# A change to a kernel

A Trainium2 kernel in raw Bass. Each change is traced through the code before it is run; then its result is given, and at the end why.

## The inputs

From the reference program:

~~~python
D_MODEL = 1024
BATCH = 1
SEQ = 512
DEPTH = 1
CTX_LEN = 256
GRID_W = 64
EPS = 1e-6
NEG_INF = -1e30
GDN_HEADS = 4
GDN_DK = 128
GDN_DV = 128
GDN_QKV = GDN_HEADS * (2 * GDN_DK + GDN_DV)
GDN_WIDTH = GDN_HEADS * GDN_DV
SHORT_CONV = 5
CHUNK = 64
ATT_HEADS = 8
ATT_KV_HEADS = 2
ATT_GROUP = ATT_HEADS // ATT_KV_HEADS
ATT_HD = 64
ATT_WIDTH = ATT_HEADS * ATT_HD
ATT_KV_WIDTH = ATT_KV_HEADS * ATT_HD
WINDOW = 128
ATT_BLOCK = 128
ROPE_BASE = 10000.0
AXIS_DIM = ATT_HD // 2
STATE_SIZES = (GDN_QKV, 2 * GDN_HEADS, 2 * GDN_HEADS, ATT_KV_WIDTH, ATT_KV_WIDTH)
REST_SIZES = (GDN_WIDTH, ATT_WIDTH, ATT_WIDTH, D_MODEL, D_MODEL)
N_STATE = GDN_QKV + 4 * GDN_HEADS + 2 * ATT_KV_WIDTH
N_IN = N_STATE + GDN_WIDTH + 2 * ATT_WIDTH + 2 * D_MODEL
DEPTH_2 = 2
PLE_DIM = 256
D_MIX = D_MODEL
MLA_HEADS = 8
MLA_NOPE = 64
MLA_ROPE = 32
MLA_V = 64
Q_LORA = 256
KV_LORA = 128
DIL_HEADS = 8
DIL_HEAD_DIM = 64
DIL_CONFIGS = ((128, 1), (512, 4), (2048, 16))
D_FF = 2816
NEG = -1e30
def setup_inputs(seed=0):
    out = dict(first_inputs(seed))
    for name, value in second_inputs(seed + 1).items():
        if name != "x":
            out[name + "_2"] = value
    return out
def setup_inputs(seed=0):
    import zlib
    import numpy as np
    out = dict(_drawn_inputs(seed))
    spreads = {}
    factors = {'ctx': 2.717,
     'norm_w': 8.0,
     'b_mod': 5.661,
     'a_log': 2.91,
     'gdn_norm_w': 26.702,
     'q_norm_w': 8.0,
     'k_norm_w': 8.0,
     'sink': 8.0,
     'q_norm_2': 58.76,
     'kv_norm_2': 29.912,
     'group_out_norm_2': 26.24,
     'norm_gains_2': 5.724}
    for name, (base, spread) in spreads.items():
        noise = np.random.default_rng([zlib.crc32(name.encode()), seed]).standard_normal(out[name].shape)
        drawn = base * np.exp(spread * noise) if base else spread * noise
        out[name] = jnp.asarray(drawn.astype(out[name].dtype))
    for name, factor in factors.items():
        out[name] = (out[name] * factor).astype(out[name].dtype)
    return out
~~~

## The kernel

This version passes the check below. Parts that the changes do not touch are left out, as marked.

~~~python
import itertools
import math
from contextlib import ExitStack, contextmanager
import concourse.bass as bass
import numpy as np
from concourse import mybir
F32 = mybir.dt.float32
F32R = mybir.dt.float32r
I32 = mybir.dt.int32
ALU = mybir.AluOpType
ACT = mybir.ActivationFunctionType
AX = mybir.AxisListType.X
P = 128
D = 1024
KD = D // P
SEQ = 512
# ... lines 17 to 20 left out
HEADS = 4
# ... lines 22 to 30 left out
D_FF = 2816
FT = D_FF // P
NORMS = 8
HD = 64
GK = 8
RAW = 4
HALF = SEQ // 2
SMALL = {}
def _small(*fields):
    at = 0
# ... lines 41 to 56 left out
        self.sem, self.base = sem, base
    def __call__(self, n):
        return self.sem, self.base + n
class Room:
    UNIT = SEQ * 4
    def __init__(self, kit, unit):
        self.kit, self.at = kit, kit.space + unit * self.UNIT
    def __call__(self, name, shape, dtype=F32):
        self.kit.placed += 1
        tensor = self.kit.nc.alloc_sbuf_tensor_at(f"{name}_at{self.kit.placed}", shape, dtype, offset=self.at)
        self.at += -(-4 * math.prod(shape[1:]) // 64) * 64
        return tensor
class Kit:
    SEMS = 39
    def __init__(self, nc, ctx, dram):
        self.nc, self.ctx, self.dram = nc, ctx, dram
        self.stage_no = 0
        self.granule = 0
        self.placed = 0
        self.counted = {}
        self.residual = ctx.enter_context(nc.sbuf_tensor("residual", [P, KD, SEQ], F32))
        self.sets = [[ctx.enter_context(nc.semaphore(f"set{s}_{i}")) for i in range(self.SEMS)] for s in range(2)]
        self.w_landed = [ctx.enter_context(nc.semaphore(f"w_landed{i}")) for i in range(RAW)]
        self.w_hi_ready = ctx.enter_context(nc.semaphore("w_hi_ready"))
        self.w_split = ctx.enter_context(nc.semaphore("w_split"))
        self.w_used = ctx.enter_context(nc.semaphore("w_used"))
        sb = lambda n, s, d=F32: ctx.enter_context(nc.sbuf_tensor(n, s, d))
        self.w_raw = sb("w_raw", [P, RAW, GK * P])
# ... lines 85 to 87 left out
        self.banks = [self.pairs[i // 2][:, i % 2 * 512:i % 2 * 512 + 512] for i in range(8)]
        self.eps = sb("eps", [P, 7])
        self.gain, self.shift, self.gate = sb("gain", [P, KD, 2]), sb("shift", [P, KD, 2]), sb("gate", [P, KD])
        self.table_stored = ctx.enter_context(nc.semaphore("table_stored"))
        self.rope_table = nc.dram_tensor("rope_table", (P, 4, SEQ), F32, kind="Internal").ap()
    def par(self, name, a=0, b=None):
        at, width = SMALL[name]
        return self.small[:, at + a:at + (width if b is None else b)]
    def square(self, name):
# ... lines 97 to 103 stand in the diff
    def take(self, granules):
        self.granule += granules
        return self.granule - granules
    def split_ring(self, slots, sb):
        self.split = slots
        self.w_hi = sb("w_hi", [P, slots, GK, P], F32R)
        self.w_lo = sb("w_lo", [P, slots, GK, P], F32R)
    def w_fetch(self, eng, g):
        if g >= N_GRANULES:
            return
        if g >= RAW:
            eng.wait_ge(self.w_split, g - RAW + 1)
        slot = g % RAW
        eng.dma_start(self.w_raw[:, slot], self.dram["weights"][g]).then_inc(self.w_landed[slot], 16)
    def w_make_hi(self, eng, g):
        if g >= N_GRANULES:
            return
        slot = g % RAW
        eng.wait_ge(self.w_landed[slot], (g - slot) * (16 // RAW) + 16)
        if g >= self.split:
            eng.wait_ge(self.w_used, g - self.split + 1)
        eng.activation(self.w_hi[:, g % self.split].rearrange("p k n -> p (k n)"), self.w_raw[:, slot],
                       ACT.Copy).then_inc(self.w_hi_ready, 1)
    def w_make_lo(self, eng, g):
        if g >= N_GRANULES:
            return
        eng.wait_ge(self.w_hi_ready, g + 1)
        eng.tensor_tensor(self.w_lo[:, g % self.split].rearrange("p k n -> p (k n)"), self.w_raw[:, g % RAW],
                          self.w_hi[:, g % self.split].rearrange("p k n -> p (k n)").bitcast(F32),
                          ALU.subtract).then_inc(self.w_split, 1)
    def w_hi_half(self, eng, g, part):
        slot, c = g % RAW, slice(part * GK * P // 2, (part + 1) * GK * P // 2)
# ... lines 136 to 138 left out
        last = eng.activation(self.w_hi[:, g % self.split].rearrange("p k n -> p (k n)")[:, c], self.w_raw[:, slot, c], ACT.Copy)
        if part:
            last.then_inc(self.w_hi_ready, 1)
    def w_lo_half(self, eng, g, part):
# ... lines 143 to 145 left out
        last = eng.tensor_tensor(self.w_lo[:, g % self.split].rearrange("p k n -> p (k n)")[:, c], self.w_raw[:, g % RAW, c],
                                 self.w_hi[:, g % self.split].rearrange("p k n -> p (k n)")[:, c].bitcast(F32), ALU.subtract)
        if part:
            last.then_inc(self.w_split, 1)
    def w_pass(self, eng, g):
        eng.wait_ge(self.w_used, g + 1)
        eng.sem_inc(self.w_hi_ready, 1)
        eng.sem_inc(self.w_split, 1)
# ... lines 154 to 156 left out
    def w_wide(self, g, part):
        s = g % self.split
        return [x[:, s, 4 * part:4 * part + 4].rearrange("p k n -> p (k n)") for x in (self.w_hi, self.w_lo)]
@contextmanager
def stage(kit):
    n = kit.stage_no
    kit.stage_no += 1
    mine, other = kit.sets[n % 2], kit.sets[1 - n % 2]
    free = iter(mine)
    with ExitStack() as ctx:
        if n:
# ... lines 168 to 178 stand in the diff
                  start=True, stop=True)
class Normed:
    def __init__(self, kit, sem, buf, src, tiles, gain, rstd, hi, lo, shift=None, offset=None):
        self.buf, self.src, self.tiles, self.gain, self.rstd, self.offset = buf, src, tiles, gain, rstd, offset
        self.hi, self.lo, self.shift = hi, lo, shift
        self.scaled, self.rounded, self.rested = sem("scaled"), sem("rounded"), sem("rested")
    def dve_part(self, dve, first=0, last=None, behind=None):
        last = self.tiles if last is None else last
        def rest(t):
            dve.wait_ge(self.rounded, t + 1)
            if self.shift is None:
                dve.tensor_tensor(self.lo(t), self.buf[:, t % 2], self.hi(t).bitcast(F32),
                                  ALU.subtract).then_inc(self.rested, 1)
            else:
                dve.scalar_tensor_tensor(self.lo(t), self.buf[:, t % 2], self.shift(t), self.hi(t).bitcast(F32), ALU.add,
                                         ALU.subtract).then_inc(self.rested, 1)
# ... lines 195 to 211 left out
        last = self.tiles if last is None else last
# ... lines 213 to 218 left out
def cols(half):
    return slice(half * HALF, (half + 1) * HALF)
class Entry:
# ... lines 222 to 227 left out
        self.kit, self.g0, self.gain, self.delta_gain, self.leave = kit, g0, gain, delta_gain, leave
        self.partial = kit.exit_work[:, 0]
        self.hi, self.lo = kit.h
# ... lines 231 to 235 left out
        self.squared, self.summed = kit.mark("squared", n), kit.mark("summed", n // 4)
        self.part_copied, self.folded = kit.mark("part_copied", 2), kit.mark("folded", 2)
        self.rooted, self.rstd_ready = kit.mark("rooted", 2), kit.mark("rstd_ready", 2)
    def dve_tiles(self, dve, makes, inverse_at):
        kit, x = self.kit, self.kit.residual
        def scale(n):
# ... lines 242 to 250 left out
        def rest(n):
            c, t = cols(n // KD), n % KD
            dve.wait_ge(*self.rounded(n + 1))
            dve.scalar_tensor_tensor(self.lo[:, t, c], x[:, t, c], self.gain(t), self.hi[:, t, c].bitcast(F32), ALU.mult,
                                     ALU.subtract).then_inc(self.h_ready.sem, 1)
# ... lines 256 to 282 left out
    def act_root(self, act, half):
        act.wait_ge(*self.folded(half + 1))
        act.activation(self.kit.rstd[:, cols(half)], self.kit.banks[self.SUM_BANK[half]][:, HALF:], ACT.Sqrt,
                       scale=1.0 / (32 * D), bias=self.kit.eps[:, 0:1]).then_inc(self.rooted.sem, 1)
# ... lines 287 to 289 left out
    def pe_sums(self, pe, batch):
        half, second = divmod(batch, 2)
# ... lines 292 to 301 left out
        kit, (half, t) = self.kit, divmod(n, KD)
# ... lines 303 to 307 left out
        last = matmul3(pe, kit.banks[self.FIRST_BANKS[m]][:, c], kit.w_tile(self.g0 + m, t),
                       (self.hi[:, t, c], self.lo[:, t, c]), t == 0, t == KD - 1)
# ... lines 310 to 329 left out
        kit, leave = self.kit, self.leave
# ... lines 331 to 340 left out
        for half in range(2):
# ... lines 342 to 361 left out
        kit, leave = self.kit, self.leave
# ... lines 363 to 373 left out
class Exit:
# ... lines 375 to 377 left out
        self.kit, self.factor, self.ends, self.full = kit, factor, ends, KD - len(ends)
# ... lines 379 to 389 left out
        for t, src, ready in self.ends:
# ... lines 391 to 393 left out
    def act_root(self, act, half):
        act.wait_ge(*self.out_summed(half + 1))
        act.activation(self.kit.rstd[:, cols(half)], self.kit.banks[self.SUM_BANK][:, cols(half)], ACT.Sqrt,
                       scale=1.0 / (D * self.factor ** 2),
# ... lines 398 to 427 left out
    at = (layer * NORMS + norm) * KD
# ... lines 429 to 431 left out
        self.kit, self.delta_gain, self.leave = kit, delta_gain, leave
# ... lines 433 to 436 left out
        for half in range(2):
# ... lines 438 to 446 left out
        for half in range(2):
# ... lines 448 to 455 left out
        kit, x = self.kit, self.kit.residual
        for half in range(2):
# ... lines 458 to 500 left out
def beside_gemm(eng, make, g0, k_tiles, tiles, body, beside_first=None, beside_second=None):
# ... lines 502 to 522 left out
        self.kit, self.pos_int, self.pos, self.ang, self.turns, self.half = kit, pos_int, pos, ang, turns, half
# ... lines 524 to 536 left out
        kit, step, n = self.kit, self.step, 0
# ... lines 538 to 575 left out
def spread_columns(kit, pe, columns, blocks, bank=1):
    for b in range(blocks):
        last = pe.matmul(kit.banks[bank][:, b * P:(b + 1) * P], columns[:, b:b + 1].to_broadcast([P, P]),
                         kit.square("ident"), start=True, stop=True)
# ... lines 580 to 582 left out
        self.kit, self.src, self.width, self.blocks, self.bank = kit, src, width, width // P, bank
        self.total, self.sq, self.root, self.columns, self.out = total, sq, root, columns, out
        self.loaded, self.squared, self.added, self.summed, self.rooted, self.inverted, self.spread, self.copied = (
            sem(f"{name}_{n}") for n in ("loaded", "squared", "added", "summed", "rooted", "inverted", "spread", "copied"))
# ... lines 587 to 623 left out
        self.kit, self.g0, self.parts, self.bank, self.rows, self.pair = kit, g0, parts, bank, rows, turned_pair
# ... lines 625 to 627 left out
        kit, g = self.kit, self.g0 + n
        slot = g % RAW
# ... lines 630 to 655 left out
def opening(kit, ctx_in, rstd_x, rstd_ctx, rstd_columns, spare, scaled_x):
    g0 = kit.take(16)
    q, k, v, qb, zb = spare
    with ExitStack() as ctx:
        sb = lambda n, s, d=F32: ctx.enter_context(kit.nc.sbuf_tensor(n, s, d))
        rows, mod = sb("mod_rows", [P, 2, 256]), sb("mod", [P, 2, KD, 2])
# ... lines 662 to 667 left out
            of_ctx = Scales(kit, sem, "ctx", ctx_in, CTX, v[:, 0, 0:CTX], (v[:, 1, 0:CTX], v[:, 2, 0:CTX]), roots[:, 1],
                            ctx_columns, rstd_ctx, 6)
# ... lines 670 to 749 left out
    nc, g0 = kit.nc, kit.granule
# ... lines 751 to 863 left out
def heads_and_gates(kit, h, raw, tokens, heads, tables, loads, gate_cols, g):
# ... lines 865 to 870 left out
    g0 = kit.take(TILES + KD)
# ... lines 872 to 879 left out
    ROWS = (4, 12, 8)
# ... lines 881 to 885 left out
        a, mag, e, u, ln_u, less, zero, u_inv, pos, decay, rest = (sb(n, [P, 48]) for n in (
            "a", "mag", "e", "u", "ln_u", "less", "zero", "u_inv", "pos", "decay", "rest"))
        rate, rows, mod = sb("rate", [P, 8]), sb("mod_rows", [P, 1, 256]), sb("mod_out", [P, 1, KD, 2])
# ... lines 889 to 1234 left out
    n, ahead, lag = len(items), 2, 1
# ... lines 1236 to 1247 left out
                                                               sem("summed"), sem("inverted"), sem("stored"))
# ... lines 1249 to 1366 left out
def delta_inverse(kit, q, k, gate_cols, levels, inverse, attend, q_dec):
    beta, big_g = gate_cols[0], gate_cols[1]
    nc = kit.nc
    H, STEPS = 64, LEVELS - 1
    with ExitStack() as ctx:
        sb = lambda n, s: ctx.enter_context(nc.sbuf_tensor("inv_" + n, s, F32))
# ... lines 1373 to 1382 left out
        upper, under = slice(0, H), slice(H, P)
# ... lines 1384 to 1648 left out
def delta_scan(kit, k, k_tok, v_tok, gate_cols, inverse, attend, q_dec, o):
    beta, _, _, beta_exp_g, exp_rest, exp_last = gate_cols
    order = ((4, 5, 0, 1, 2, 3), (5, 4, 3, 2, 1, 0))
    with ExitStack() as ctx:
        sb = lambda n, s: ctx.enter_context(kit.nc.sbuf_tensor("scan_" + n, s, F32))
# ... lines 1654 to 1780 left out
def closing(kit, o, yb, rstd_columns):
    GATES, RING, OUT = 20, 6, KD
    PAIRS = (3, 1, 2, 0)
    g0 = kit.take(GATES + KD + OUT)
    g1 = g0 + GATES
    g2 = g1 + KD
    with ExitStack() as ctx:
        sb = lambda n, s, d=F32: ctx.enter_context(kit.nc.sbuf_tensor(n, s, d))
# ... lines 1789 to 1795 left out
        with stage(kit) as (block, sem):
            drained, spread = sem("drained"), sem("spread")
            squared, summed, rooted, inverted = sem("squared"), sem("summed"), sem("rooted"), sem("inverted")
            scaled, a_ready, a_rounded, a_rested = sem("scaled"), sem("a_ready"), sem("a_rounded"), sem("a_rested")
# ... lines 1800 to 1803 left out
            normed = normed_h(kit, sem, h_buf, kit.residual, SEQ, 0, rstd_bank, h_hi, h_lo, 0)
# ... lines 1805 to 1966 left out
def first_block(kit):
    nc = kit.nc
    dram = kit.dram
    with ExitStack() as outer:
# ... lines 1971 to 1974 left out
        with ExitStack() as state:
            sb = lambda n, s, d=F32: state.enter_context(nc.sbuf_tensor(n, s, d))
# ... lines 1977 to 1981 left out
            with ExitStack() as attn:
# ... lines 1983 to 1989 left out
                with ExitStack() as proj:
# ... lines 1991 to 2002 left out
                    with ExitStack() as early:
                        ctx_lo = early.enter_context(nc.sbuf_tensor("ctx_lo", [P, KD, CTX], F32R))
                        h_x, h_ctx = (h_hi, h_lo), (ctx_hi, ctx_lo)
                        def normed(sem):
                            return (shifted_h(kit, sem, x_buf, scaled_x, 0, *h_x),
                                    normed_h(kit, sem, ctx_buf, ctx_in, CTX, 1, rstd_ctx, *h_ctx, 0))
# ... lines 2009 to 2037 left out
def shifted_h(kit, sem, buf, scaled, who, h_hi, h_lo):
    return Normed(kit, sem, buf, scaled, KD, lambda t: kit.gain[:, t, who:who + 1], None, lambda t: h_hi[:, t],
                  lambda t: h_lo[:, t], offset=lambda t: kit.shift[:, t, who:who + 1])
def normed_h(kit, sem, buf, src, width, who, rstd, h_hi, h_lo, at):
    return Normed(kit, sem, buf, lambda t: src[:, t], KD, lambda t: kit.gain[:, t, who:who + 1], lambda t: rstd[:, 0:width],
                  lambda t: h_hi[:, t, at:at + width], lambda t: h_lo[:, t, at:at + width],
                  lambda t: kit.shift[:, t, who:who + 1])
class Ffn:
# ... lines 2046 to 2076 stand in the diff
            for which in range(f == 1, 2):
                g = self.g0 + 2 * f + which
                pe.wait_ge(kit.w_split, g + 1)
                for k in range(KD):
                    last = matmul3(pe, kit.banks[self.BANKS[f % 3][which]][:, :], kit.w_tile(g, k), (hi[:, k], lo[:, k]),
# ... lines 2082 to 2088 stand in the diff
                pe.wait_ge(*self.out_stored(t - 3))
            for k in range(FT):
                if t == 0 and k == FT - 1:
                    pe.wait_ge(*self.a_rested(FT))
                g = self.g1 + 3 * t + k // GK
                if k % GK == 0:
                    pe.wait_ge(kit.w_split, g + 1)
                last = matmul3(pe, kit.banks[self.DOWN_BANKS[t % 4]][:, :], kit.w_tile(g, k % GK), (a_hi[:, k], a_lo[:, k]), k == 0,
                               k == FT - 1)
# ... lines 2098 to 2100 left out
        for half in range(2):
            for k in range(FT):
                if half == 0 and k % GK == 0:
                    pe.wait_ge(kit.w_split, g + k // GK + 1)
                last = matmul3(pe, self.last_half(half), kit.w_tile(g + k // GK, k % GK),
                               (a_hi[:, k, cols(half)], a_lo[:, k, cols(half)]), k == 0, k == FT - 1)
                if half == 1 and (k % GK == GK - 1 or k == FT - 1):
                    last.then_inc(kit.w_used, 1)
                if half == 1 and k == 4:
# ... lines 2110 to 2142 stand in the diff
        def rest(f):
            dve.wait_ge(*self.a_rounded(f + 1))
            dve.tensor_tensor(a_lo[:, f], self.a[:, f % 2], a_hi[:, f].bitcast(F32),
                              ALU.subtract).then_inc(self.a_rested.sem, 1)
        def drain(f, which, dst, scaled):
# ... lines 2148 to 2155 stand in the diff
                self.entry.dve_rstd(dve, 1)
                dve.wait_ge(*self.entry.rstd_ready(2))
            if f >= 2:
                dve.wait_ge(*self.a_ready(f - 1))
# ... lines 2160 to 2174 stand in the diff
                kit.w_make_lo(dve, g1 + n)
            dve.wait_ge(kit.w_used, g1 + 3 * (t + 1))
            dve.tensor_copy(kit.delta[:, t], kit.banks[self.DOWN_BANKS[t % 4]][:, :]).then_inc(self.out_stored.sem, 1)
        kit.w_make_lo(dve, g1 + 3 * KD)
class Mixer:
# ... lines 2180 to 2189 left out
    def __init__(self, kit, layer, delta_gain, leave, b):
        self.kit, self.layer, self.b, self.made, self.leave = kit, layer, b, leave.makes, leave
        self.g0, self.u0, self.v0, self.o0 = kit.take(self.TILES), kit.take(3), kit.take(4), kit.take(KD)
        self.entry = Entry(kit, self.g0, gains(kit, layer, 2), delta_gain, leave)
        mark = kit.mark
        self.loaded, self.ones_set = mark("loaded", 32), mark("ones_set", 2)
        self.drained, self.columns_turned, self.columns_ready = mark("in_drained", 12), mark("columns_turned", 1), mark("columns_ready", 1)
# ... lines 2197 to 2211 left out
        self.out_stored, self.half_done = mark("out_stored", self.full), mark("half_done", 2)
# ... lines 2213 to 2230 left out
    def rope_job(self, r):
# ... lines 2232 to 2234 left out
        if r < 5:
            raw = self.kit.delta[:, 2 * (r - 1)]
# ... lines 2237 to 2242 left out
    def swap(self, sp, r):
        src, _, rows, _, ready = self.rope_job(r)
# ... lines 2245 to 2248 left out
        for at in range(*(HD, HD + 32, rows) if r == 0 else (0, P, rows)):
# ... lines 2250 to 2262 left out
        kit, b = self.kit, self.b
# ... lines 2264 to 2275 left out
    def pool(self, pool):
        kit, b = self.kit, self.b
# ... lines 2278 to 2281 left out
        for r in range(self.ROPES):
            src, _, _, table, ready = self.rope_job(r)
# ... lines 2284 to 2295 left out
    def pe(self, pe):
        kit, b, h = self.kit, self.b, self.kit.h
        g0, u0, v0, o0 = self.g0, self.u0, self.v0, self.o0
# ... lines 2299 to 2327 left out
        for j in range(self.UPS):
# ... lines 2329 to 2344 left out
            if j in (2, 3):
                src, _, _, _, ready = self.rope_job(j + 4)
# ... lines 2347 to 2410 left out
        hi, lo = h
# ... lines 2412 to 2451 left out
        for half in range(2):
# ... lines 2453 to 2464 left out
        kit, b, g0, o0 = self.kit, self.b, self.g0, self.o0
        hi, _ = kit.h
# ... lines 2467 to 2530 left out
        done = 0
# ... lines 2532 to 2564 left out
        kit, b, g0, o0 = self.kit, self.b, self.g0, self.o0
        hi, lo = kit.h
# ... lines 2567 to 2693 left out
class GatedExit(Exit):
# ... lines 2695 to 2697 left out
        super().__init__(kit, 1, [(t, lambda half, t=t: kit.delta[:, t, cols(half)], lambda half, t=t: ple.gated(
            t + 1 + 2 * half)) for t in (KD - 2, KD - 1)])
# ... lines 2700 to 2706 left out
    def act_root(self, act, half):
# ... lines 2708 to 2710 left out
        act.activation(self.root_columns(half), self.kit.banks[self.SUM_BANK][:, 2 * half:2 * half + 2], ACT.Sqrt,
                       scale=1.0 / D, bias=self.kit.eps[:, 0:1]).then_inc(self.out_rooted.sem, 1)
# ... lines 2713 to 2743 left out
class Ple:
    EMB_BANKS = (0, 1, 4, 7)
    BANKS = {0: 0, 1: 1, 2: 7, 3: 3, 4: 0, 5: 1}
    def __init__(self, kit, layer, delta_gain, before, emb, sig):
        self.kit, self.before, self.e0, self.emb, self.sig = kit, before, kit.take(3), emb, sig
        self.g0, self.full = kit.take(KD), KD - 2
        self.entry = Entry(kit, self.g0, gains(kit, layer, 6), delta_gain, before.exit)
# ... lines 2751 to 2753 left out
        self.half_done = kit.mark("half_done", 2)
# ... lines 2755 to 2762 left out
        kit, (hi, lo), e0, g0 = self.kit, self.kit.h, self.e0, self.g0
# ... lines 2764 to 2896 left out
    def dve(self, dve):
# ... lines 2898 to 2901 left out
        def multiply(t):
            dve.wait_ge(*self.sig_ready(t + 1))
            dve.tensor_tensor(kit.delta[:, t], self.emb[:, t], self.sig[:, t % 2], ALU.mult).then_inc(self.gated.sem, 1)
# ... lines 2905 to 2922 left out
DELTA_UNIT, RSTD_UNIT, H_UNIT, RING_UNIT, EXIT_UNIT, WORK_UNIT, ARENA_UNIT = 0, 8, 9, 25, 41, 44, 48
SPACE_UNITS = 92
def layer_buffers(kit):
    kit.delta = Room(kit, DELTA_UNIT)("delta", [P, KD, SEQ])
    kit.rstd = Room(kit, RSTD_UNIT)("rstd", [P, SEQ])
    room = Room(kit, H_UNIT)
    kit.h = room("h_hi", [P, KD, SEQ], F32R), room("h_lo", [P, KD, SEQ], F32R)
# ... lines 2930 to 2935 stand in the diff
    def place(unit, *tensors):
        room = Room(kit, unit)
        for name, shape, *dtype in tensors:
            b[name] = room(name, shape, *dtype)
    place(ARENA_UNIT, ("emb", [P, KD, SEQ]), ("sig", [P, 2, SEQ]))
    place(ARENA_UNIT, ("kd", [P, 4, SEQ]), ("mask", [P, 2, 512]), ("qh", [P, 8, SEQ]), ("kh", [P, 8, SEQ]),
# ... lines 2942 to 2951 left out
def program(nc, dram):
    with ExitStack() as ctx:
        kit = Kit(nc, ctx, dram)
        with ExitStack() as first:
            sb = lambda n, s, d=F32: first.enter_context(nc.sbuf_tensor(n, s, d))
            kit.split_ring(4, sb)
            kit.c_wide = sb("c_wide", [P, KD, 32])
            first_block(kit)
        with ExitStack() as layers:
# ... lines 2961 to 2966 stand in the diff
            for layer in range(LAYERS):
                leave = sublayers[-1].exit if sublayers else None
                sublayers.append(Ffn(kit, layer, 0, gains(kit, layer - 1, 7) if leave else None, leave))
                sublayers.append(Mixer(kit, layer, gains(kit, layer, 1), sublayers[-1].exit, b))
                sublayers.append(Ffn(kit, layer, 1, gains(kit, layer, 3), sublayers[-1].exit))
# ... lines 2972 to 2980 left out
def pack_weights(x):
    parts = []
# ... lines 2983 to 3042 left out
    def cols(v):
        return np.moveaxis(v.reshape(*v.shape[:-1], -1, P), -1, 0)
# ... lines 3045 to 3111 left out
~~~

## The check

Each version is built for the chip and then run in the instruction-level simulator with its race detector on. The run must end, and the outputs must be finite and agree with the reference within bounds. A version can fail by a data race, a semaphore race, a deadlock, NaN or inf, wrong values, a read of memory that it has not written, or a refusal by the build. The simulator fills memory that was never written with NaN and refuses most reads of bytes that still belong to an earlier tile. The race detector takes semaphore waits and drains, with what follows from them, as order. Queue order serves between TensorE's matmuls and transposes, except in the row-tile case below; on another engine it does not order a compute instruction's write after an earlier compute instruction's read, whatever the distance. It also counts as data races, when nothing orders them, two engines on one PSUM bank and 32-partition quadrant, reads included; two matmuls from different row tiles of one tiling mode into one bank and quadrant; and two Pool instructions in which different Q7 cores both read or both write the same 16 partitions, the cores being counted from each operand's start partition. A wait on an engine's compute instruction covers its earlier compute instructions. Most reads of SBUF or PSUM bytes last written under another tensor's name are refused, padding included.

## Change 1, to the kernel above

~~~diff
--- before.py
+++ after.py
@@ -97,7 +97,8 @@
         return self.squares[:, SQUARES.index(name), :]
     def mark(self, name, total):
         if name not in self.counted:
-            self.counted[name] = [self.ctx.enter_context(self.nc.semaphore("of_" + name)), 0]
+            sem = next(self.stage_sems, None)
+            self.counted[name] = [sem if sem is not None else self.ctx.enter_context(self.nc.semaphore("of_" + name)), 0]
         entry = self.counted[name]
         entry[1] += total
         return Mark(entry[0], entry[1] - total)
@@ -168,11 +169,11 @@
             kit.nc.gpsimd.sem_clear(range(other[0].num, other[-1].num + 1))
         st = ctx.enter_context(kit.nc.Block(no_gpsimd_drain=True))
         yield st, lambda _name: next(free)
-def matmul3(pe, out, stationary, moving, start, stop):
+def matmul3(pe, out, stationary, moving, start, stop, reopened=False):
     (sh, sl), (mh, ml) = stationary, moving
-    pe.matmul(out, sh, mh, start=start, stop=False)
-    pe.matmul(out, sh, ml, start=False, stop=False)
-    return pe.matmul(out, sl, mh, start=False, stop=stop)
+    pe.matmul(out, sh, mh, start=start, stop=False, skip_group_check=reopened)
+    pe.matmul(out, sh, ml, start=False, stop=False, skip_group_check=reopened)
+    return pe.matmul(out, sl, mh, start=False, stop=stop, skip_group_check=reopened)
 def idle_products(kit, pe, bank, count):
     for _ in range(count):
         pe.matmul(kit.banks[bank][:, 0:HALF], kit.square("ones"), kit.squares[:, 0:2, :].rearrange("p a n -> p (a n)"),
@@ -2046,31 +2047,145 @@
     GRANULES, UP = 2 * FT + 3 * KD, 2 * FT
     BANKS = ((0, 1), (7, 4), (3, 6))
     DOWN_BANKS = (5, 7, 4, 2)
+    FAST = 4
+    PAIRS = FT - FAST
+    ORDER = ("under_left", "gate_0", "all_but_right", "under", "gate_1", "up_1", "all")
+    SUM_ORDER = ("under_left", "under", "all_but_right", "all")
+    FORM, MOVING = len(ORDER), ("across", "second", "first_rest", "low_0", "corner", "high_0", "high_1")
+    MOVING_OF = ("second", "low_0", "first_rest", "across", "high_0", "corner", "high_1")
+    P7, P1, P6, P5, P2, P4, P3 = range(7)
     def __init__(self, kit, layer, which, delta_gain, leave):
         self.kit, self.g0 = kit, kit.take(self.GRANULES)
-        self.g1 = self.g0 + self.UP
+        self.g1, self.gf = self.g0 + self.UP, self.g0 + 2 * self.FAST
         self.made = leave.makes if leave else 0
         self.entry = Entry(kit, self.g0, gains(kit, layer, 4 * which), delta_gain, leave)
-        self.gate_scaled, self.up_scaled, self.gate_silu, self.a_ready, self.a_rounded, self.a_rested = (
-            kit.mark(n, FT) for n in ("gate_scaled", "up_scaled", "gate_silu", "a_ready", "a_rounded", "a_rested"))
+        mark = kit.mark
+        self.gate_scaled, self.up_scaled, self.gate_silu = (mark(n, self.FAST) for n in ("gate_scaled", "up_scaled", "gate_silu"))
+        self.a_ready, self.a_rounded, self.a_rested = (mark(n, FT) for n in ("a_ready", "a_rounded", "a_rested"))
+        self.normed, self.mixed_dve, self.mixed_pool = mark("normed", KD), mark("mixed_dve", 2), mark("mixed_pool", 2)
+        self.moving_rounded, self.moving_rested = mark("moving_rounded", 7), mark("moving_rested", 7)
+        self.left_free, self.summed = mark("left_free", 1), mark("form_summed", 4 * self.PAIRS)
+        self.form_hi, self.form_lo, self.form_used = (mark(n, self.FORM * self.PAIRS) for n in ("form_hi", "form_lo", "form_used"))
+        self.first_copied, self.left_silu, self.right_silu = (mark(n, self.PAIRS) for n in (
+            "first_copied", "left_silu", "right_silu"))
+        self.combined = mark("combined", 5 * self.PAIRS)
         self.entry.idle = 10 if which == 0 else 0
-        self.out_stored, self.half_done = kit.mark("out_stored", KD - 1), kit.mark("half_done", 1)
+        self.out_stored, self.half_done = mark("out_stored", KD - 1), mark("half_done", 1)
         self.exit = Exit(kit, 0.5, [(KD - 1, self.last_half, lambda half: (kit.w_used, self.g1 + 3 * KD) if half else
                                      self.half_done(1))])
         self.exit.source = lambda t, half: self.last_half(half) if t == KD - 1 else kit.delta[:, t, cols(half)]
         self.exit.makes, self.exit.third_at = 1, 1
         self.gate, self.a = kit.work[:, 0:2], kit.work[:, 2:4]
+        self.pair_banks = (self.BANKS[self.FAST % 3] + (5, 2), self.BANKS[(self.FAST + 1) % 3] + self.BANKS[(self.FAST + 2) % 3])
     def last_half(self, half):
         return self.kit.banks[(6, 3)[half]][:, 0:HALF]
+    def pair_bank(self, i, which):
+        return self.kit.banks[self.pair_banks[i % 2]["xyzv".index(which)]][:, 0:HALF]
+    def used(self, i, product):
+        return self.form_used(self.FORM * i + product + 1)
+    def combined_at(self, i, what):
+        return self.combined(5 * i + 1 + ("u2", "u3", "c22", "c21", "c12").index(what))
+    def form_place(self, q):
+        at = (2 * (self.gf % 4) + q) % 8
+        return [x[:, at // 2, 4 * (at % 2):4 * (at % 2) + 4] for x in (self.kit.w_hi, self.kit.w_lo)]
+    def granule_free(self, j):
+        return max(q for q in range(self.FORM * self.PAIRS) if q % 8 // 2 == (2 * self.PAIRS + j) % 4) + 1
+    def raw(self, i, block):
+        which, part = {"gate_0": (0, 0), "gate_1": (0, 1), "up_0": (1, 0), "up_1": (1, 1)}[block]
+        return self.kit.w_raw[:, (self.gf + 2 * i + which) % RAW, part * 512:part * 512 + 512]
+    def landed(self, i, block):
+        g = self.gf + 2 * i + (block[0] == "u")
+        slot = g % RAW
+        return self.kit.w_landed[slot], (g - slot) * (16 // RAW) + 16
+    def sum_slot(self, i, name):
+        return self.kit.exit_work[:, (4 * i + self.SUM_ORDER.index(name)) % 3]
+    def form_source(self, i, j):
+        name = self.ORDER[j]
+        return self.sum_slot(i, name) if name in self.SUM_ORDER else self.raw(i, name)
+    def moving_place(self, name):
+        kit = self.kit
+        h = lambda rows, half: [x[:, rows:rows + 4, cols(half)] for x in kit.h]
+        tail = lambda: [x[:, FT - 2:FT].rearrange("p a (b n) -> p (a b) n", b=2) for x in kit.a]
+        return {"low_0": lambda: h(0, 0), "corner": lambda: h(0, 1), "high_0": lambda: h(4, 0), "high_1": lambda: h(4, 1),
+                "second": tail, "across": lambda: [kit.mixed_in_delta[:, x] for x in (0, 1)],
+                "first_rest": lambda: [kit.mixed_in_delta[:, x] for x in (2, 3)]}[name]()
+    def moving_source(self, name):
+        kit = self.kit
+        block = lambda rows, half: kit.normed[:, rows:rows + 4, cols(half)]
+        return {"low_0": lambda: block(0, 0), "low_1": lambda: block(0, 1), "high_0": lambda: block(4, 0),
+                "high_1": lambda: block(4, 1), "across": lambda: kit.mixed[:, 0], "first_rest": lambda: kit.mixed[:, 1],
+                "second": lambda: kit.mixed[:, 2], "corner": lambda: kit.mixed[:, 3]}[name]()
     def sp(self, sp):
         fetch_ahead(self.kit, sp, self.g0, self.GRANULES)
+    def pool_sum(self, pool, i, name):
+        n = 4 * i + self.SUM_ORDER.index(name)
+        if n >= 3:
+            before, old = divmod(n - 3, 4)
+            pool.wait_ge(*self.form_lo(self.FORM * before + self.ORDER.index(self.SUM_ORDER[old]) + 1))
+            pool.wait_ge(*self.summed(n - 1))
+        if name == "under_left":
+            for block in ("gate_0", "up_0"):
+                pool.wait_ge(*self.landed(i, block))
+            parts = self.raw(i, "gate_0"), self.raw(i, "up_0")
+        elif name == "under":
+            parts = self.raw(i, "up_0"), self.raw(i, "up_1")
+        elif name == "all_but_right":
+            pool.wait_ge(*self.summed(4 * i + 2))
+            parts = self.sum_slot(i, "under"), self.raw(i, "gate_0")
+        else:
+            pool.wait_ge(*self.summed(4 * i + 3))
+            parts = self.sum_slot(i, "all_but_right"), self.raw(i, "gate_1")
+        pool.tensor_tensor(self.sum_slot(i, name), *parts, ALU.add).then_inc(self.summed.sem, 1)
     def pool(self, pool):
+        src = self.moving_source
+        pool.wait_ge(*self.entry.folded(2))
+        self.pool_sum(pool, 0, "under_left")
+        self.pool_sum(pool, 0, "under")
+        pool.wait_ge(*self.normed(KD))
+        pool.tensor_tensor(src("second"), src("high_1"), src("low_1"), ALU.subtract).then_inc(self.mixed_pool.sem, 1)
+        self.pool_sum(pool, 0, "all_but_right")
+        pool.wait_ge(*self.mixed_dve(2))
+        pool.tensor_tensor(src("corner"), src("first_rest"), src("high_0"), ALU.subtract).then_inc(self.mixed_pool.sem, 1)
+        self.pool_sum(pool, 0, "all")
+        for i in range(1, self.PAIRS):
+            for name in self.SUM_ORDER:
+                self.pool_sum(pool, i, name)
         self.exit.pool(pool)
+    def pe_pairs(self, pe):
+        kit = self.kit
+        for i in range(self.PAIRS):
+            for j in (self.P7, self.P1, self.P6, self.P5, self.P2, self.P4, self.P3):
+                q, bank = self.FORM * i + j, "zxyvxzv"[j]
+                if i == 0 and j == 0:
+                    pe.wait_ge(*self.gate_scaled(self.FAST - 2))
+                    pe.wait_ge(*self.up_scaled(self.FAST - 2))
+                if i == 1 and j == 0:
+                    pe.wait_ge(*self.gate_scaled(self.FAST))
+                    pe.wait_ge(*self.up_scaled(self.FAST))
+                if i == 0:
+                    pe.wait_ge(*self.moving_rested(self.MOVING.index(self.MOVING_OF[j]) + 1))
+                if i >= 2 and j < 4:
+                    pe.wait_ge(*(self.combined_at(i - 2, "c21"), self.left_silu(i - 1), self.combined_at(i - 2, "u2"),
+                                 self.combined_at(i - 2, "c12"))[j])
+                if j == self.P2:
+                    pe.wait_ge(*self.first_copied(i + 1))
+                if j == self.P4:
+                    pe.wait_ge(*self.combined_at(i, "u3"))
+                if j == self.P3:
+                    pe.wait_ge(*self.combined_at(i, "c22"))
+                pe.wait_ge(*self.form_lo(q + 1))
+                w_hi, w_lo = self.form_place(q)
+                hi, lo = self.moving_place(self.MOVING_OF[j])
+                for k in range(4):
+                    last = matmul3(pe, self.pair_bank(i, bank), (w_hi[:, k], w_lo[:, k]), (hi[:, k], lo[:, k]),
+                                   k == 0 and j < 4, k == 3, j >= 4)
+                last.then_inc(self.form_used.sem, 1)
+        pe.sem_inc(kit.w_used, 2 * self.PAIRS)
     def pe(self, pe):
         kit, (hi, lo) = self.kit, self.kit.h
         a_hi, a_lo = kit.a
         self.entry.pe(pe)
-        for f in range(1, FT):
+        for f in range(1, self.FAST):
             if f >= 3:
                 pe.wait_ge(*self.gate_scaled(f - 2))
                 pe.wait_ge(*self.up_scaled(f - 2))
@@ -2082,7 +2197,10 @@
                                    k == 0, k == KD - 1)
                     if f == 1 and k == 1:
                         self.entry.pe_fold(pe, 1)
+                    if f == self.FAST - 1 and which and k == 3:
+                        last.then_inc(self.left_free.sem, 1)
                 last.then_inc(kit.w_used, 1)
+        self.pe_pairs(pe)
         pe.wait_ge(*self.a_rested(FT - 1))
         for t in range(KD - 1):
             if t >= 4:
@@ -2110,33 +2228,143 @@
                     self.exit.pe_sum(pe, 0)
             if half == 0:
                 last.then_inc(self.half_done.sem, 1)
+    def act_form(self, act, i, j):
+        kit, q, name = self.kit, self.FORM * i + j, self.ORDER[j]
+        if i == self.PAIRS:
+            return
+        if q >= 8:
+            act.wait_ge(*self.form_used(q - 7))
+        else:
+            act.wait_ge(kit.w_used, self.gf + q // 2 - 3)
+        if name in self.SUM_ORDER:
+            act.wait_ge(*self.summed(4 * i + self.SUM_ORDER.index(name) + 1))
+        else:
+            act.wait_ge(*self.landed(i, name))
+        act.activation(self.form_place(q)[0].rearrange("p k n -> p (k n)"), self.form_source(i, j),
+                       ACT.Copy).then_inc(self.form_hi.sem, 1)
+    def act_moving(self, act, name):
+        kit = self.kit
+        if name in ("across", "first_rest"):
+            act.wait_ge(*self.mixed_dve(1 + (name == "first_rest")))
+        if name in ("second", "corner"):
+            act.wait_ge(*self.mixed_pool(1 + (name == "corner")))
+        if name in ("low_0", "corner"):
+            act.wait_ge(*self.left_free(1))
+        if name in ("high_0", "high_1"):
+            act.wait_ge(kit.w_used, self.gf)
+        if name == "low_0":
+            act.wait_ge(*self.normed(KD))
+        act.activation(self.moving_place(name)[0], self.moving_source(name), ACT.Copy,
+                       scale=-1.0 if name == "first_rest" else 1.0).then_inc(self.moving_rounded.sem, 1)
+    def act_down_first(self, act, j):
+        act.wait_ge(*self.form_used(self.granule_free(j)))
+        self.kit.w_make_hi(act, self.g1 + j)
     def act(self, act):
         kit, g0, g1 = self.kit, self.g0, self.g1
         a_hi, _ = kit.a
+        half = slice(HALF, SEQ)
         def round_up(f):
             act.wait_ge(*self.a_ready(f + 1))
+            if f >= FT - 2:
+                act.wait_ge(*self.used(self.PAIRS - 1, self.P7))
             act.activation(a_hi[:, f], self.a[:, f % 2], ACT.Copy).then_inc(self.a_rounded.sem, 1)
         if self.made == 0:
             kit.w_make_hi(act, g0)
         self.entry.act(act, max(self.made, 1))
-        for f in range(FT):
-            kit.w_make_hi(act, g0 + 2 * f + 4)
+        for f in range(self.FAST):
+            ahead = f - self.FAST + 2
+            if ahead < 0:
+                kit.w_make_hi(act, g0 + 2 * f + 4)
+            else:
+                for q in (4 * ahead, 4 * ahead + 1):
+                    self.act_form(act, *divmod(q, self.FORM))
             if f == 0:
                 self.entry.act_root(act, 1)
             if f:
                 round_up(f - 1)
             act.wait_ge(*self.gate_scaled(f + 1))
             act.activation(self.gate[:, f % 2], self.gate[:, f % 2], ACT.Silu).then_inc(self.gate_silu.sem, 1)
-            if f < FT - 1:
+            if f == self.FAST - 2:
+                for name in self.MOVING[:3]:
+                    self.act_moving(act, name)
+            if ahead < 0:
                 kit.w_make_hi(act, g0 + 2 * f + 5)
+            elif ahead == 0:
+                for q in (2, 3):
+                    self.act_form(act, *divmod(q, self.FORM))
+        for name in self.MOVING[3:5]:
+            self.act_moving(act, name)
+        self.act_form(act, 0, 6)
+        for name in self.MOVING[5:]:
+            self.act_moving(act, name)
+        act.sem_inc(kit.w_hi_ready, 2 * self.PAIRS)
+        for i in range(self.PAIRS):
+            f, last = self.FAST + i, i == self.PAIRS - 1
+            gate = self.gate[:, f % 2]
+            self.act_form(act, i + 1, 0)
+            if i:
+                self.act_right_silu(act, i - 1)
+            self.act_form(act, i + 1, 1)
+            round_up(f - 1)
+            act.wait_ge(*self.used(i, self.P1))
+            act.activation(gate[:, half], self.pair_bank(i, "x"), ACT.Copy).then_inc(self.first_copied.sem, 1)
+            self.act_form(act, i + 1, 2)
+            self.act_form(act, i + 1, 3)
+            if last:
+                self.act_down_first(act, 0)
+            self.act_form(act, i + 1, 4)
+            act.wait_ge(*self.used(i, self.P2))
+            act.activation(gate[:, 0:HALF], self.pair_bank(i, "x"), ACT.Silu).then_inc(self.left_silu.sem, 1)
+            if last:
+                self.act_down_first(act, 1)
+            self.act_form(act, i + 1, 5)
+            self.act_form(act, i + 1, 6)
+        self.act_right_silu(act, self.PAIRS - 1)
+        self.act_down_first(act, 2)
         round_up(FT - 1)
         self.exit.act_root_table(act)
         for t in range(KD - 1):
             for n in range(3 * t + 3, 3 * t + 6):
+                if n == 3:
+                    act.wait_ge(*self.form_used(self.granule_free(n)))
                 kit.w_make_hi(act, g1 + n)
             act.wait_ge(*self.out_stored(t + 1))
             self.exit.act_square(act, t)
         kit.w_make_hi(act, g1 + 3 * KD)
+    def act_right_silu(self, act, i):
+        gate = self.gate[:, (self.FAST + i) % 2, HALF:SEQ]
+        act.wait_ge(*self.combined_at(i, "c12"))
+        act.activation(gate, gate, ACT.Silu).then_inc(self.right_silu.sem, 1)
+    def dve_form(self, dve, i, j):
+        if i == self.PAIRS:
+            return
+        q = self.FORM * i + j
+        hi, lo = (x.rearrange("p k n -> p (k n)") for x in self.form_place(q))
+        dve.wait_ge(*self.form_hi(q + 1))
+        done = dve.tensor_tensor(lo, self.form_source(i, j), hi.bitcast(F32), ALU.subtract)
+        done.then_inc(self.form_lo.sem, 1)
+        if j == self.FORM - 1:
+            dve.wait_ge(*self.form_lo(q + 1))
+            dve.sem_inc(self.kit.w_split, 2)
+    def dve_moving(self, dve, name):
+        hi, lo = self.moving_place(name)
+        dve.wait_ge(*self.moving_rounded(self.MOVING.index(name) + 1))
+        dve.scalar_tensor_tensor(lo, self.moving_source(name), -1.0 if name == "first_rest" else 1.0, hi.bitcast(F32), ALU.mult,
+                                 ALU.subtract).then_inc(self.moving_rested.sem, 1)
+    def dve_combine(self, dve, i, what):
+        f = self.FAST + i
+        left, right = slice(0, HALF), slice(HALF, SEQ)
+        u, up = self.gate[:, f % 2], self.a[:, f % 2]
+        after, out, part, bank = {
+            "u2": (self.P6, u[:, right], u[:, right], "y"), "u3": (self.P7, up[:, right], u[:, right], "z"),
+            "c22": (self.P5, up[:, right], up[:, right], "v"), "c21": (self.P4, up[:, left], u[:, right], "z"),
+            "c12": (self.P3, u[:, right], u[:, right], "v")}[what]
+        if what == "u2":
+            dve.wait_ge(*self.first_copied(i + 1))
+        if what in ("u3", "c22"):
+            dve.wait_ge(*self.combined_at(i, "u2" if what == "u3" else "u3"))
+        dve.wait_ge(*self.used(i, after))
+        dve.tensor_tensor(out, part, self.pair_bank(i, bank), ALU.add).then_inc(self.combined.sem, 1)
     def dve(self, dve):
         kit, g0, g1 = self.kit, self.g0, self.g1
         a_hi, a_lo = kit.a
@@ -2148,8 +2376,15 @@
             dve.wait_ge(kit.w_used, g0 + 2 * f + which + 1)
             dve.tensor_tensor(dst[:, f % 2], kit.banks[self.BANKS[f % 3][which]][:, :], kit.rstd[:, :],
                               ALU.mult).then_inc(scaled.sem, 1)
+        def multiply(i):
+            f = self.FAST + i
+            dve.wait_ge(*self.right_silu(i + 1))
+            dve.scalar_tensor_tensor(self.a[:, f % 2], self.a[:, f % 2], -1.0, self.gate[:, f % 2], ALU.mult,
+                                     ALU.mult).then_inc(self.a_ready.sem, 1)
         self.entry.dve(dve, self.made)
-        for f in range(FT):
+        src = self.moving_source
+        for f in range(self.FAST):
+            ahead = f - self.FAST + 2
             if f == 0:
                 self.entry.dve_rstd(dve, 0)
                 kit.w_make_lo(dve, g0 + 4)
@@ -2160,15 +2395,64 @@
             drain(f, 0, self.gate, self.gate_scaled)
             if f:
                 rest(f - 1)
-                kit.w_make_lo(dve, g0 + 2 * f + 4)
+                if ahead < 0:
+                    kit.w_make_lo(dve, g0 + 2 * f + 4)
+                else:
+                    for q in (4 * ahead, 4 * ahead + 1):
+                        self.dve_form(dve, *divmod(q, self.FORM))
             if f >= 2:
                 dve.wait_ge(*self.a_rested(f - 1))
             drain(f, 1, self.a, self.up_scaled)
-            if f < FT - 1:
+            if f == self.FAST - 2:
+                for name in self.MOVING[:3]:
+                    self.dve_moving(dve, name)
+            if ahead < 0:
                 kit.w_make_lo(dve, g0 + 2 * f + 5)
+            elif ahead == 0:
+                for q in (2, 3):
+                    self.dve_form(dve, *divmod(q, self.FORM))
             dve.wait_ge(*self.up_scaled(f + 1))
             dve.wait_ge(*self.gate_silu(f + 1))
             dve.tensor_tensor(self.a[:, f % 2], self.a[:, f % 2], self.gate[:, f % 2], ALU.mult).then_inc(self.a_ready.sem, 1)
+            if f == 0:
+                for t in range(KD):
+                    dve.scalar_tensor_tensor(kit.normed[:, t], kit.residual[:, t], self.entry.gain(t), kit.rstd[:, :], ALU.mult,
+                                             ALU.mult).then_inc(self.normed.sem, 1)
+            if f == 1:
+                dve.wait_ge(*self.normed(KD))
+                dve.tensor_tensor(src("across"), src("low_0"), src("low_1"), ALU.subtract).then_inc(self.mixed_dve.sem, 1)
+                dve.wait_ge(*self.mixed_dve(1))
+                dve.tensor_tensor(src("first_rest"), src("across"), src("high_1"), ALU.add).then_inc(self.mixed_dve.sem, 1)
+        for name in self.MOVING[3:5]:
+            self.dve_moving(dve, name)
+        self.dve_form(dve, 0, 6)
+        for name in self.MOVING[5:]:
+            self.dve_moving(dve, name)
+        for i in range(self.PAIRS):
+            f, last = self.FAST + i, i == self.PAIRS - 1
+            if i:
+                self.dve_combine(dve, i - 1, "c12")
+            self.dve_form(dve, i + 1, 0)
+            if i:
+                multiply(i - 1)
+            self.dve_form(dve, i + 1, 1)
+            rest(f - 1)
+            self.dve_form(dve, i + 1, 2)
+            self.dve_combine(dve, i, "u2")
+            self.dve_combine(dve, i, "u3")
+            self.dve_form(dve, i + 1, 3)
+            if last:
+                kit.w_make_lo(dve, g1)
+            self.dve_combine(dve, i, "c22")
+            self.dve_form(dve, i + 1, 4)
+            if last:
+                kit.w_make_lo(dve, g1 + 1)
+            self.dve_form(dve, i + 1, 5)
+            self.dve_combine(dve, i, "c21")
+            self.dve_form(dve, i + 1, 6)
+        self.dve_combine(dve, self.PAIRS - 1, "c12")
+        kit.w_make_lo(dve, g1 + 2)
+        multiply(self.PAIRS - 1)
         rest(FT - 1)
         for t in range(KD - 1):
             for n in range(3 * t + 3, 3 * t + 6):
@@ -2930,6 +3214,9 @@
     kit.split_ring(4, Room(kit, RING_UNIT))
     kit.exit_work = Room(kit, EXIT_UNIT)("exit_work", [P, 3, SEQ])
     kit.work = Room(kit, WORK_UNIT)("work", [P, 4, SEQ])
+    kit.mixed_in_delta = Room(kit, DELTA_UNIT)("mixed_in_delta", [P, 4, 4, HALF], F32R)
+    kit.normed = Room(kit, ARENA_UNIT + 8)("normed", [P, KD, SEQ])
+    kit.mixed = Room(kit, ARENA_UNIT + FT + 8)("mixed", [P, 4, 4, HALF])
     arena = Room(kit, ARENA_UNIT)
     kit.a = arena("a_hi", [P, FT, SEQ], F32R), arena("a_lo", [P, FT, SEQ], F32R)
     b = {}
@@ -2961,6 +3248,7 @@
             kit.space = -(-nc.sbuf_base // 64) * 64
             layers.enter_context(nc.sbuf_tensor("layers_space", [P, SPACE_UNITS * SEQ + 80], F32))
             b = layer_buffers(kit)
+            kit.stage_sems = iter(kit.sets[kit.stage_no % 2])
             for name, width in (("peak", 4), ("inv", 4), ("by_token", 4), ("m_total", 8), ("m_root", 8), ("m_inv", 8)):
                 b[name] = layers.enter_context(nc.sbuf_tensor(name, [P, width], F32))
             sublayers = []
~~~

### Trace

1. Hunks in order.
 - `mark`: takes semaphores from `kit.stage_sems` before allocating new ones.
 - `matmul3`: gains `reopened`, passed as `skip_group_check`.
 - `Ffn.__init__`: FAST=4, PAIRS=18, seven products per pair, new marks, `pair_banks` (7,4,5,2) for even pairs and (3,6,0,1) for odd.
 - Helpers: half-slot weight places in `w_hi`/`w_lo`, raw blocks, sum slots in `exit_work`, moving operands in `h`, the tail of `a`, and `mixed_in_delta`.
 - `pool`: weight sums and two input differences.
 - `pe`/`pe_pairs`: rows 0..3 in the old way, then 18 pairs × 7 products, then one `sem_inc` on `w_used`.
 - `act`, `dve`: forms, moving operands, combines, first down granules.
 - `layer_buffers`: `mixed_in_delta`, `normed`, `mixed`. `program`: sets `stage_sems`.

2. Do the borrowed semaphores start at zero? Stage n clears `other`, that is `sets[1 - n % 2]`. The last stage has n = stage_no−1, so it cleared `sets[stage_no % 2]`, which is the set handed to `iter`. They are clean as far as the printed lines show. A `mark` before that assignment would fail, but no printed line in `first_block` makes one.

3. Is the algebra right? Take row two as −up.
 - `under_left` = gate_0+up_0, multiplied by high_1−low_1, is P7.
 - P5 = (up_0+up_1)(low_0−low_1).
 - P6 = `all_but_right` times −T2, and `first_rest` carries scale −1.
 - P4 = up_1·T4, with `corner` = first_rest−high_0.
 - x gathers P1+P2, z P7+P4, v P5+P3.
 - `c21` = U2 + z, `c12` = U2 + v, `c22` = U3 + P5.
 
 The up half therefore comes out negated, and `multiply` applies −1.0. `normed` already holds rstd, and both halves of rstd are ready at f=0 through `dve.wait_ge(*self.entry.rstd_ready(2))`. The values are right.

4. Aliases. `normed` covers units 56..63, which are a_hi rows 8..15. `mixed` covers 78..85, a_lo rows 8..15. Is a_hi[8] written while `normed` is still read? `round_up(8)` comes at i=5, after every `act_moving`, and it waits for an `a_ready` that follows the DVE moving parts. The tail rows 20 and 21 hold "second"; `round_up` for f ≥ 20 waits `self.used(self.PAIRS - 1, self.P7)`. `mixed_in_delta` fills units 0..7, and `delta` is rewritten before any printed later read. These close.

5. PSUM. Pair 0 starts in 7, 4, 5, 2 after `gate_scaled(2)` and `up_scaled(2)`, which cover f=1 in (7,4). Pair 1 waits for 4, covering (3,6) and (0,1). Pair i≥2 waits c21, left_silu, u2, c12 of pair i−2 for z, x, y, v: the last reader of each bank. The reopened products use `start` False, so P2 adds onto P1, because the Trainium skill's PSUM page says a matmul without `first_mm` accumulates where the bit is set. P2 waits `first_copied`, P4 waits u3, P3 waits c22: no reader meets a writer.

6. Sum slots. n=3 ("all", pair 0) reuses slot 0, waiting form_lo(1) and summed(2). n=4 reuses slot 1 ("under"), waiting its form_lo (4) and summed(3), the Pool reader `all_but_right`. Both kinds of reader are covered. Raw granules are released by `dve.sem_inc(self.kit.w_split, 2)` only after form 6, which itself needs the fourth sum.

7. Opening order. At f=2 ACT issues q=0,1, waiting w_used ≥ gf−3 = g0+5, the gate granule of f=2. q=2,3 need g0+6; q=4,5 at f=3 need g0+7; q=6 needs g0+8. PE reaches each from granules made at f=0,1, namely g0+4 to g0+7. The q=2 sum needs `normed`, written by DVE at f=0; "all" needs `mixed_dve(2)` from f=1. No cycle here.

8. Middle pair, i=8. ACT makes the forms of pair 9, each waiting form_used(q−7), the product eight earlier; q=63 waits 56, the last product of pair 7. PE product 56 onward needs pair-8 forms made in trip 7, `first_copied`, `left_silu(7)`, and combines of pairs 6 and 8. DVE issues u2, u3, c22, c21 with forms between them, whose `form_hi` depends on pair-7 and pair-8 products:
 - form j=3 before c22 has q=66, waiting form_used(59), which is P6 of pair 8;
 - form j=4, after c22, waits 60, P5.
 
 This progresses.

9. Counters over the pairs. `w_hi_ready` gets 36 at once from ACT before its loop, giving g1. `w_split` gets 2 per pair. `w_used` stands at gf = g0+8 after the fast rows, and gets its 36 only from `pe.sem_inc(kit.w_used, 2 * self.PAIRS)`, which is indented outside `for i`, after P3 of the last pair. Is any wait on `w_used` above g0+8 needed before that point? The last trip has to be run.

10. Last trip, i=17, g1 = g0+44.
 - ACT: after `first_copied`, `self.act_down_first(act, 0)`. Its first wait is `granule_free(0)`: the half-slots of granule g1 are last filled by q=120 and 121, so form_used(122), P6 of pair 17; met. Then `w_make_hi(act, g1)`: g ≥ split, so `eng.wait_ge(self.w_used, g - self.split + 1)` asks w_used ≥ g1−3 = g0+41. The value is g0+8. ACT stops until PE's `sem_inc`.
 - DVE: u2, u3, then `if last: kit.w_make_lo(dve, g1)`, which waits `w_hi_ready` ≥ g1+1. The value is g1 after ACT's bulk increment; only `w_make_hi(g1)` can add the next one. DVE stops before `self.dve_combine(dve, i, "c22")`.
 - PE: P7, P1, P6, P5 run; P2 has `first_copied`; P4 has u3. At P3, `pe.wait_ge(*self.combined_at(i, "c22"))` waits for DVE, and the `sem_inc` stands behind it in the same stream.

11. Can anything else raise `w_used`? The printed PE code adds one per granule and this block. A later `w_used` increment belongs to down products, also behind. The ring is 4 slots through `split_ring(4, Room(kit, RING_UNIT))`, so the wait is not skipped. The cycle ACT → PE → DVE → ACT has no outside entry.

12. Weighing. The remaining accesses traced close: slots, banks, aliases and algebra. The stall in the first FFN's pair 17 does not depend on timing: PE needs c22, DVE needs the high part of granule g1, and ACT needs a `w_used` value that PE adds only after c22. No earlier fault was found, so the expected first failure is a deadlock.

Verdict before the run: it deadlocks (chance of passing: 4 in 100).

### Result

The version deadlocked.

~~~text
DeadlockException: Deadlock detected!
simulate(): machine quiescent with 9 timeline(s) still parked — deadlock:
  Core 0: DVE waits for ACT, ACT waits for PE, PE waits for DVE.
  Core 0: DVE is stuck at I-31564 (TensorTensor, kernel.py:132): w_hi_ready (Sem182) is 127 and must be >= 128. ACT I-26831 (Activation, kernel.py:126) would add 1, but ACT is stuck at it; 198 more instructions would add to it.
  Core 0: ACT is stuck at I-26831 (Activation, kernel.py:126): w_used (Sem184) is 91 and must be >= 124. PE I-11855 (EventSemaphore, just before kernel.py:174) would add 36, but comes 13 instructions after I-11842, where PE is stuck; 197 more instructions would add to it.
  Core 0: PE is stuck at I-11842 (EventSemaphore, just before kernel.py:174): set1_29 (Sem168) is 87 and must be >= 88. DVE I-31567 (TensorTensor, kernel.py:2367) would add 1, but comes 2 instructions after I-31564, where DVE is stuck; 272 more instructions would add to it.
  Core 0: SP is stuck at I-9022 (DMACopy, kernel.py:118): w_split (Sem183) is 127 and must be >= 128. DVE I-31564 (TensorTensor, kernel.py:132) would add 1, but DVE is stuck at it; 249 more instructions would add to it.
  Core 0: PL is stuck at I-25098 (TensorTensor, kernel.py:417): set1_32 (Sem171) is 0 and must be >= 2. ACT I-26859 (Activation, kernel.py:388) would add 1, but comes 17 
~~~

## Trying a fix

Step 10 found it: ACT's w_used 91 is g0+8 against 124, g1-3; DVE lacks w_hi_ready 128, g1+1; PE lacks set1_29 88, c22 of pair 17. PE's 36 must precede P3. The second edit guards another place: last c12 rewrites what c21 reads.

~~~diff
--- before.py
+++ after.py
@@ -2181,5 +2181,6 @@
                                    k == 0 and j < 4, k == 3, j >= 4)
                 last.then_inc(self.form_used.sem, 1)
-        pe.sem_inc(kit.w_used, 2 * self.PAIRS)
+                if i == self.PAIRS - 1 and j == self.P5:
+                    pe.sem_inc(kit.w_used, 2 * self.PAIRS)
     def pe(self, pe):
         kit, (hi, lo) = self.kit, self.kit.h
@@ -2362,4 +2363,6 @@
         if what == "u2":
             dve.wait_ge(*self.first_copied(i + 1))
+        if what == "c12":
+            dve.wait_ge(*self.combined_at(i, "c21"))
         if what in ("u3", "c22"):
             dve.wait_ge(*self.combined_at(i, "u2" if what == "u3" else "u3"))
~~~

PE reaches P5 without granule g1, so ACT then DVE proceed and c22 frees P3. up_scaled(FAST) already orders the fast w_used increments first; form_used(granule_free(j)) still guards each slot. The last trip has no form between c21 and c12, so the added wait orders c12's write after c21's read; it cannot block, since c21 stands earlier on DVE. The risk is a hidden fault in the tail or in left-out exit code. Chance of passing: 82 in 100.

The patched version passed the check.

The run confirms the moved increment cures the deadlock, with nothing of the change given up; the patched version was not run on a chip. "PE's 36 must precede P3" is false: putting `kit.w_make_lo(dve, g1)` behind `c22` would also open the cycle. The `c12` wait adds order: in the first 17 pairs form 6's wait already covers `c21`. In the last pair no printed wait orders `c12`'s write after `c21`'s read, and the check does not take queue order on DVE as order there.

## Why change 1 failed

The deciding rule comes from the code: each stream blocks at its wait, and the only increment stands behind another blocked wait. A chip would hang too, since the engines synchronise only through semaphores. Before the change `last.then_inc(kit.w_used, 1)` followed each granule in the loop over rows 1 to 21, so `w_used` kept step with PE. With the increment moved, the `form_used` waits in `act_down_first`, and in `act` for n = 3, still guard slot reuse.

The trace in hindsight. The verdict was right, and step 10 decided it: the message confirms its three waits. The run reached the last pair, so the opening and middle pairs of steps 7 and 8 did not stall in this FFN. The values and aliases of steps 3 to 6 are not shown by the deadlocked run; the patched version, which keeps those lines apart from one added wait before `c12`, supports them in the simulator. Step 2 rested partly on left-out lines of `first_block`. Step 12 went too far in saying that the remaining accesses close: no step traced `c12` of the last pair against the read by `c21`. The deadlock came before the end of that pair, so the run does not show how the check takes those two accesses.

To carry over. When per-granule semaphore increments are gathered into one bulk increment after a loop, run the last trip and check whether work prefetched inside it waits for a count that the bulk increment alone supplies.
